# A change to a kernel

A Trainium2 kernel in Tile. Each change is traced through the code before it is run; then its result is given, and at the end why.

## The reference

~~~python
import jax, jax.numpy as jnp
from jax import lax
import numpy as np
D_MODEL = 2048
BATCH = 1
SEQ = 256
DEPTH = 2
HEAD_DIM = 128
ATTN_WIDTH = D_MODEL // 2
N_Q_HEADS = ATTN_WIDTH // HEAD_DIM
N_KV_HEADS = max(1, N_Q_HEADS // 4)
GQA_GROUP = N_Q_HEADS // N_KV_HEADS
KV_WIDTH = N_KV_HEADS * HEAD_DIM
WINDOW = 128
BLOCK = 128
GMLP_WIDTH = D_MODEL - ATTN_WIDTH
GMLP_HEAD_DIM = 128
N_GMLP_HEADS = GMLP_WIDTH // GMLP_HEAD_DIM
CHUNK = 128
IN_WIDTH = ATTN_WIDTH + 2 * KV_WIDTH + 2 * GMLP_WIDTH
D_FF = 5632
CONV_WIDTH = 3
ROPE_THETA = 10000.0
EPS = 1e-6
MASK_VALUE = -1e30
kernel_name = "hybrid_window_gqa_sgu_convffn_encoder"
def rms_norm(x, g):
    xf = x.astype(jnp.float32)
    y = xf * lax.rsqrt(jnp.mean(xf * xf, axis=-1, keepdims=True) + EPS)
    return (y * g.astype(jnp.float32)).astype(x.dtype)
def layer_norm(x, g, b):
    xf = x.astype(jnp.float32)
    mu = jnp.mean(xf, axis=-1, keepdims=True)
    xc = xf - mu
    y = xc * lax.rsqrt(jnp.mean(xc * xc, axis=-1, keepdims=True) + EPS)
    return (y * g.astype(jnp.float32) + b.astype(jnp.float32)).astype(x.dtype)
def rope_tables(seq):
    inv_freq = ROPE_THETA ** (-jnp.arange(0, HEAD_DIM, 2, dtype=jnp.float32) / HEAD_DIM)
    ang = jnp.arange(seq, dtype=jnp.float32)[:, None] * inv_freq[None, :]
    return jnp.cos(ang), jnp.sin(ang)
def apply_rope(x, cos, sin):
    xf = x.astype(jnp.float32)
    x1, x2 = jnp.split(xf, 2, axis=-1)
    c = cos[None, :, None, :]
    s = sin[None, :, None, :]
    return jnp.concatenate([x1 * c - x2 * s, x2 * c + x1 * s], axis=-1).astype(x.dtype)
def banded_window_attention(q, k, v, sink):
    B, S, _, D = q.shape
    nb = S // BLOCK
    qb = q.reshape(B, nb, BLOCK, N_KV_HEADS, GQA_GROUP, D)
    def band(t):
        tp = jnp.pad(t, ((0, 0), (BLOCK, BLOCK), (0, 0), (0, 0)))
        tp = tp.reshape(B, nb + 2, BLOCK, N_KV_HEADS, D)
        return jnp.concatenate([tp[:, :-2], tp[:, 1:-1], tp[:, 2:]], axis=2)
    kb, vb = band(k), band(v)
    s = jnp.einsum('bnqhgd,bnkhd->bnhgqk', qb, kb).astype(jnp.float32) * (D ** -0.5)
    blk = jnp.arange(nb)[:, None, None]
    q_pos = blk * BLOCK + jnp.arange(BLOCK)[None, :, None]
    k_pos = blk * BLOCK - BLOCK + jnp.arange(3 * BLOCK)[None, None, :]
    valid = (jnp.abs(k_pos - q_pos) <= WINDOW) & (k_pos >= 0) & (k_pos < S)
    s = jnp.where(valid[None, :, None, None], s, MASK_VALUE)
    sk = sink.astype(jnp.float32).reshape(N_KV_HEADS, GQA_GROUP)[None, None, :, :, None, None]
    m = jnp.maximum(jnp.max(s, axis=-1, keepdims=True), sk)
    p = jnp.exp(s - m)
    probs = p / (jnp.sum(p, axis=-1, keepdims=True) + jnp.exp(sk - m))
    out = jnp.einsum('bnhgqk,bnkhd->bnqhgd', probs.astype(v.dtype), vb)
    return out.reshape(B, S, N_Q_HEADS * D)
def chunked_spatial_gating(u, v, ln_g, ln_b, w_s, b_s):
    B, S, _ = u.shape
    nc = S // CHUNK
    vn = layer_norm(v, ln_g, ln_b).reshape(B, nc, CHUNK, N_GMLP_HEADS, GMLP_HEAD_DIM)
    f = jnp.einsum('hpq,bcqhd->bcphd', w_s, vn) + b_s.T[None, None, :, :, None]
    return u * f.reshape(B, S, GMLP_WIDTH)
def depthwise_conv_centred(h, w, b):
    S = h.shape[1]
    half = CONV_WIDTH // 2
    hp = jnp.pad(h, ((0, 0), (half, half), (0, 0)))
    out = b
    for t in range(CONV_WIDTH):
        out = out + hp[:, t:t + S] * w[t]
    return out
def conv_gated_ffn(h, w_up, conv_w, conv_b, w_down):
    a = depthwise_conv_centred(h @ w_up, conv_w, conv_b)
    g, u = jnp.split(a, 2, axis=-1)
    return (jax.nn.silu(g) * u) @ w_down
def setup_inputs(seed: int = 0) -> dict:
    key = jax.random.key(seed)
    ks = jax.random.split(key, 20)
    f32 = jnp.float32
    nrm = lambda k, shape, scale: jax.random.normal(k, shape, f32) * scale
    res_scale = (2.0 * DEPTH) ** -0.5
    return {
        "x": jax.random.normal(ks[0], (BATCH, SEQ, D_MODEL), f32),
        "norm1_g": 1.0 + nrm(ks[1], (DEPTH, D_MODEL), 0.02),
        "w_in": nrm(ks[2], (DEPTH, D_MODEL, IN_WIDTH), D_MODEL ** -0.5),
        "q_norm_g": 1.0 + nrm(ks[3], (DEPTH, HEAD_DIM), 0.02),
        "k_norm_g": 1.0 + nrm(ks[4], (DEPTH, HEAD_DIM), 0.02),
        "sink": nrm(ks[5], (DEPTH, N_Q_HEADS), 0.5),
        "sgu_ln_g": 1.0 + nrm(ks[6], (DEPTH, GMLP_WIDTH), 0.02),
        "sgu_ln_b": nrm(ks[7], (DEPTH, GMLP_WIDTH), 0.02),
        "w_s": nrm(ks[8], (DEPTH, N_GMLP_HEADS, CHUNK, CHUNK), 0.5 * CHUNK ** -0.5),
        "b_s": 1.0 + nrm(ks[9], (DEPTH, N_GMLP_HEADS, CHUNK), 0.02),
        "attn_out_g": 1.0 + nrm(ks[10], (DEPTH, ATTN_WIDTH), 0.02),
        "sgu_out_g": 1.0 + nrm(ks[11], (DEPTH, GMLP_WIDTH), 0.02),
        "w_o": nrm(ks[12], (DEPTH, D_MODEL, D_MODEL), D_MODEL ** -0.5 * res_scale),
        "norm2_g": 1.0 + nrm(ks[13], (DEPTH, D_MODEL), 0.02),
        "w_up": nrm(ks[14], (DEPTH, D_MODEL, 2 * D_FF), D_MODEL ** -0.5),
        "conv_w": nrm(ks[15], (DEPTH, CONV_WIDTH, 2 * D_FF), CONV_WIDTH ** -0.5),
        "conv_b": nrm(ks[16], (DEPTH, 2 * D_FF), 0.01),
        "w_down": nrm(ks[17], (DEPTH, D_FF, D_MODEL), D_FF ** -0.5 * res_scale),
    }
def reference(x, norm1_g, w_in, q_norm_g, k_norm_g, sink, sgu_ln_g, sgu_ln_b, w_s, b_s,
              attn_out_g, sgu_out_g, w_o, norm2_g, w_up, conv_w, conv_b, w_down):
    B, S, _ = x.shape
    cos, sin = rope_tables(S)
    splits = [ATTN_WIDTH, ATTN_WIDTH + KV_WIDTH, ATTN_WIDTH + 2 * KV_WIDTH,
              ATTN_WIDTH + 2 * KV_WIDTH + GMLP_WIDTH]
    for l in range(DEPTH):
        h = rms_norm(x, norm1_g[l])
        q, k, v, gu, gv = jnp.split(h @ w_in[l], splits, axis=-1)
        q = apply_rope(rms_norm(q.reshape(B, S, N_Q_HEADS, HEAD_DIM), q_norm_g[l]), cos, sin)
        k = apply_rope(rms_norm(k.reshape(B, S, N_KV_HEADS, HEAD_DIM), k_norm_g[l]), cos, sin)
        v = v.reshape(B, S, N_KV_HEADS, HEAD_DIM)
        attn = banded_window_attention(q, k, v, sink[l])
        sgu = chunked_spatial_gating(jax.nn.gelu(gu), jax.nn.gelu(gv),
                                     sgu_ln_g[l], sgu_ln_b[l], w_s[l], b_s[l])
        mixed = jnp.concatenate([rms_norm(attn, attn_out_g[l]), rms_norm(sgu, sgu_out_g[l])], axis=-1)
        x = x + mixed @ w_o[l]
        x = x + conv_gated_ffn(rms_norm(x, norm2_g[l]), w_up[l], conv_w[l], conv_b[l], w_down[l])
    return x
_drawn_inputs = setup_inputs
def setup_inputs(seed=0):
    import zlib
    import numpy as np
    out = dict(_drawn_inputs(seed))
    spreads = {}
    factors = {'norm1_g': 3.239,
     'q_norm_g': 8.0,
     'k_norm_g': 8.0,
     'sink': 8.0,
     'sgu_ln_g': 8.0,
     'sgu_ln_b': 8.0,
     'b_s': 7.399,
     'attn_out_g': 6.052,
     'sgu_out_g': 6.297,
     'norm2_g': 5.563,
     'conv_b': 8.0}
    for name, (base, spread) in spreads.items():
        noise = np.random.default_rng([zlib.crc32(name.encode()), seed]).standard_normal(out[name].shape)
        drawn = base * np.exp(spread * noise) if base else spread * noise
        out[name] = __import__('jax').numpy.asarray(drawn.astype(out[name].dtype))
    for name, factor in factors.items():
        out[name] = (out[name] * factor).astype(out[name].dtype)
    return out
~~~

## The kernel

This version passes the check below.

~~~python
from contextlib import ExitStack
import concourse.bass as bass
import concourse.tile as tile
from concourse import mybir
from concourse.masks import make_identity
from concourse._compat import with_exitstack
F32 = mybir.dt.float32
F32R = mybir.dt.float32r
AF = mybir.ActivationFunctionType
ALU = mybir.AluOpType
AX = mybir.AxisListType
P = 128
D = 2048
SEQ = 256
DEPTH = 2
DFF = 5632
HD = 128
NQ = 8
EPS = 1e-6
MASKED = -1e30
NK = D // P
NF = DFF // P
W = 512
KB = 4
UW = 256
UB = 8
AHEAD = 100000
WARM = 9
C_N1, C_AG, C_SG, C_N2, C_CW = 0, 16, 24, 32, 48
N_COL = 48 + 4 * 2 * NF
R_QG, R_KG, R_SINK, R_LG, R_LB, R_BS = 0, 128, 256, 264, 264 + 1024, 264 + 2048
@with_exitstack
def encoder(ctx: ExitStack, tc: tile.TileContext, xT, x, w_in, w_gu, w_o, w_up, w_down, wsT, pcol, prow, rope, out):
    nc = tc.nc
    pool = lambda name, bufs, **kw: ctx.enter_context(tc.tile_pool(name=name, bufs=bufs, **kw))
    const = pool("const", 1)
    lay = pool("lay", 2)
    slots = pool("slots", 43)
    rowp = pool("rowp", 4)
    evp = pool("evp", 4)
    rawp = pool("rawp", 3)
    hip = pool("hip", 4)
    lop = pool("lop", 4)
    scr = pool("scr", 4)
    small = pool("small", 2)
    mmp = pool("mmp", 3, space=bass.MemoryType.PSUM)
    tpp = pool("tpp", 2, space=bass.MemoryType.PSUM)
    def sl(shape, dt=F32):
        return slots.tile(shape, dt, tag="sl", name="sl")
    def row(tag):
        return rowp.tile([P, W], F32, tag=tag, name=tag)
    def ev():
        return evp.tile([P, 2, SEQ], F32, tag="ev", name="ev")
    def sc(shape):
        return scr.tile(shape, F32, tag="sc", name="sc")
    def st(shape, tag):
        return small.tile(shape, F32, tag=tag, name=tag)
    def mm():
        return mmp.tile([P, 2, W], F32, tag="mm", name="mm")
    def tp(shape):
        return tpp.tile(shape, F32, tag="tp", name="tp")
    xr = const.tile([P, 2, D], F32, tag="xr", name="xr")
    def urgent():
        return tc.high_priority(offset=AHEAD)
    def load_first(dst, src):
        tc.keep_in_program_order(nc.sync.dma_start(dst, src))
    with urgent():
        pc = lay.tile([P, N_COL], F32, tag="pc", name="pc")
        nc.scalar.dma_start(pc[:, :C_CW], pcol[0, :, :C_CW])
    ones = const.tile([P, P], F32, tag="ones", name="ones")
    with urgent():
        nc.vector.memset(ones, 1.0)
        warm = tp([P, P])
        for _ in range(WARM):
            nc.tensor.matmul(warm, ones, ones, start=True, stop=True)
        xs = [sl([P, 2, SEQ]) for _ in range(2)]
        first_raws = [rawp.tile([P, 4 * W], F32, tag="raw", name="raw") for _ in range(2)]
        for k in range(KB):
            load_first(xs[k // 2][:, k % 2, :], xT[:, k, :])
            load_first(first_raws[0][:, k * W : (k + 1) * W], w_in[0, 2, :, k * W : (k + 1) * W])
        for k in range(KB):
            load_first(first_raws[1][:, k * W : (k + 1) * W], w_in[0, 0, :, k * W : (k + 1) * W])
    mhalf = const.tile([P, 8], F32, tag="mhalf", name="mhalf")
    nc.scalar.activation(mhalf, ones[:, :8], AF.Copy, scale=-0.5)
    def lo_part(lo, part, hi):
        nc.vector.tensor_tensor(out=lo, in0=part, in1=hi.bitcast(F32), op=ALU.subtract)
    def split_weights(src, loaded=None, later=None):
        n = src.shape[-1]
        with urgent():
            raw = loaded
            if raw is None:
                raw = rawp.tile([P, 4 * W], F32, tag="raw", name="raw")
                nc.sync.dma_start(raw[:, :n], src)
            step = 2 * W if loaded is None else W
            his, los = [], []
            for h in range(0, n, 2 * W):
                hi = hip.tile([P, 2 * W], F32R, tag="hi", name="hi")
                lo = lop.tile([P, 2 * W], F32R, tag="lo", name="lo") if later is None else None
                for a in range(0, 2 * W, step):
                    part = raw[:, h + a : h + a + step]
                    cs = slice(a, a + step)
                    nc.scalar.activation(hi[:, cs], part, AF.Copy)
                    if later is None:
                        lo_part(lo[:, cs], part, hi[:, cs])
                    else:
                        later.append((part, hi[:, cs]))
                his.append(hi)
                los.append(lo)
        return his, los
    def split_later(later):
        los = []
        with urgent():
            for part, hi in later:
                lo = lop.tile([P, 2 * W], F32R, tag="lo", name="lo")
                lo_part(lo, part, hi)
                los.append(lo)
        return los
    def latest(engine=mybir.EngineType.PE):
        return next(i for i in reversed(nc.cur_bb.bb.instructions) if i.engine == engine)
    waiting = []
    def let_in():
        while waiting:
            with tc.issue_after(latest()), urgent():
                waiting.pop(0)()
    def rows_by_cols(ps, acts, src, first, last, raw=None, apart=False):
        his, los = split_weights(src, raw)
        def product(m, kk, part):
            cs = slice(kk % 2 * W, (kk % 2 + 1) * W)
            w = (his if part < 2 else los)[kk // 2][:, cs]
            nc.tensor.matmul(
                ps[m], acts[kk][:, part % 2, m * P : (m + 1) * P], w,
                start=first and kk == 0 and part == 0, stop=last and kk == KB - 1 and part == 2,
            )
        if apart:
            for m in range(2):
                for kk in range(KB):
                    for part in range(3):
                        product(m, kk, part)
            return
        for kk in range(KB):
            for m in range(2):
                product(m, kk, 0)
                product(m, kk, 1)
            for m in range(2):
                product(m, kk, 2)
            if kk == 1:
                let_in()
    def unit(acts, w):
        ps = mm()
        his, los = [], []
        for b in range(0, NK, UB):
            h, lo = split_weights(w[:, b * UW : (b + UB) * UW])
            his += h
            los += lo
        def tile_of(tiles, k, i):
            c = k % KB * UW + i * P
            return tiles[k // KB][:, c : c + P]
        for k in range(NK):
            for i in range(2):
                x1 = acts[k].rearrange("p a b -> p (a b)")
                nc.tensor.matmul(ps[:, i, :], tile_of(his, k, i), x1, start=k == 0, stop=False)
            if k == 5:
                let_in()
        for i in range(2):
            for k in range(NK):
                nc.tensor.matmul(
                    ps[:, i, :SEQ], tile_of(los, k, i), acts[k][:, 0, :], start=False, stop=k == NK - 1
                )
        return ps
    def pair(acts, ws):
        pss, his, los, later = [mm(), mm()], [], [], []
        for n, w in enumerate(ws):
            hs = []
            for b in range(0, len(acts), UB):
                h, lo = split_weights(w[:, b * UW : (b + UB) * UW], later=later if n else None)
                hs += h
                los += lo if n == 0 else []
            for k in range(len(acts)):
                for i in range(2):
                    c = k % KB * UW + i * P
                    x1 = acts[k].rearrange("p a b -> p (a b)")
                    nc.tensor.matmul(pss[n][:, i, :], hs[k // KB][:, c : c + P], x1, start=k == 0, stop=False)
        for n in range(2):
            los = split_later(later) if n else los
            for k in range(len(acts)):
                for i in range(2):
                    c = k % KB * UW + i * P
                    nc.tensor.matmul(
                        pss[n][:, i, :SEQ], los[k // KB][:, c : c + P], acts[k][:, 0, :], start=False, stop=k == len(acts) - 1
                    )
        return pss
    def joined(ps):
        with urgent():
            rest = ev()
            nc.scalar.copy(rest, ps[:, :, SEQ:])
            s = ev()
            nc.vector.tensor_tensor(out=s, in0=ps[:, :, :SEQ], in1=rest, op=ALU.add)
        return s
    def split_act(src, g):
        t = sl([P, 2, SEQ], F32R)
        nc.scalar.activation(t[:, 0, :], src, AF.Copy, scale=g)
        nc.vector.scalar_tensor_tensor(
            out=t[:, 1, :], in0=src, scalar=g, in1=t[:, 0, :].bitcast(F32), op0=ALU.mult, op1=ALU.subtract
        )
        return t
    def split_plain(src):
        t = sl([P, 2, SEQ], F32R)
        nc.scalar.activation(t[:, 0, :], src, AF.Copy)
        nc.vector.tensor_tensor(out=t[:, 1, :], in0=src, in1=t[:, 0, :].bitcast(F32), op=ALU.subtract)
        return t
    def parts(src, shape):
        hi, lo = sl(shape, F32R), sl(shape, F32R)
        nc.scalar.activation(hi, src, AF.Copy)
        nc.vector.tensor_tensor(out=lo, in0=src, in1=hi.bitcast(F32), op=ALU.subtract)
        return hi, lo
    def matmul3(out, a, b, start=True, stop=True):
        nc.tensor.matmul(out, a[0], b[0], start=start, stop=False)
        nc.tensor.matmul(out, a[0], b[1], start=False, stop=False)
        nc.tensor.matmul(out, a[1], b[0], start=False, stop=stop)
    def add_squares(acc, src, first):
        if first:
            nc.scalar.activation(acc, src, AF.Square)
        else:
            junk = sc([P, 2, SEQ])
            nc.scalar.activation(junk, src, AF.Square)
            nc.vector.tensor_tensor(out=acc, in0=acc, in1=junk, op=ALU.add)
    def inv_rms(sums, n, tag, width, r=None):
        v = st([P, width], tag + "v")
        nc.vector.tensor_scalar(v, sums, 1.0 / n, EPS, op0=ALU.mult, op1=ALU.add)
        r = st([P, width], tag + "r") if r is None else r
        nc.gpsimd.tensor_tensor(out=r, in0=v, in1=mhalf[:, :width], op=ALU.pow)
        return r
    def inv_rms_cols(acc, n, tag):
        nc.vector.tensor_tensor(out=acc[:, 0, :], in0=acc[:, 0, :], in1=acc[:, 1, :], op=ALU.add)
        got = st([P, 2], tag + "r")
        def turned():
            t = tp([P, 2, P])
            for m in range(2):
                nc.tensor.transpose(t[:, m, :], acc[:, 0, m * P : (m + 1) * P], ident)
            v = st([P, 2], tag + "s")
            nc.vector.tensor_reduce(out=v, in_=t, axis=AX.X, op=ALU.add)
            inv_rms(v, n, tag, 2, got)
        waiting.append(turned)
        return got
    def sum_squares(ssq, c):
        for m in range(2):
            junk = sc([P, W])
            nc.scalar.activation(junk, xr[:, m, c * W : (c + 1) * W], AF.Square, accum_out=ssq[:, m, c : c + 1])
    def inv_rms_rows(ssq, tag):
        v = st([P, 2], tag + "s")
        nc.vector.tensor_reduce(out=v, in_=ssq, axis=AX.X, op=ALU.add)
        return inv_rms(v, D, tag, 2)
    def as_rows(r):
        rb = lay.tile([P, SEQ], F32, tag="rb", name="rb")
        def turned():
            t = tp([P, SEQ])
            for m in range(2):
                nc.tensor.transpose(t[:, m * P : (m + 1) * P], r[:, m : m + 1].to_broadcast([P, P]), ident)
            nc.scalar.copy(rb, t)
        waiting.append(turned)
        return rb
    def layer_params(l, eng):
        pc = lay.tile([P, N_COL], F32, tag="pc", name="pc")
        eng.dma_start(pc[:, :C_CW], pcol[l, :, :C_CW])
        return pc
    def layer_params_rest(l, pc, eng):
        qk = lay.tile([P, 264], F32, tag="qk", name="qk")
        eng.dma_start(qk, prow[l : l + 1, 0:264].partition_broadcast(P))
        eng.dma_start(pc[:, C_CW:], pcol[l, :, C_CW:])
        return qk
    def rope_tables(qk, ropes):
        tabs = []
        for g0 in (R_QG, R_KG):
            t = sl([P, 2, 2, HD])
            for m in range(2):
                nc.vector.tensor_tensor(out=t[:, 0, m, :], in0=ropes[:, 0, m, :], in1=qk[:, g0 : g0 + HD], op=ALU.mult)
                for a, b in ((0, 64), (64, 0)):
                    nc.vector.tensor_tensor(
                        out=t[:, 1, m, a : a + 64],
                        in0=ropes[:, 1, m, a : a + 64],
                        in1=qk[:, g0 + b : g0 + b + 64],
                        op=ALU.mult,
                    )
            tabs.append(t)
        nsink = lay.tile([P, NQ], F32, tag="nsink", name="nsink")
        nc.vector.tensor_scalar_mul(nsink, qk[:, R_SINK : R_SINK + NQ], -1.0)
        return tabs, nsink
    def gating_tables(l):
        ws = [sl([P, 4, P]) for _ in range(2)]
        for i in range(2):
            nc.sync.dma_start(ws[i], wsT[l, :, 4 * i : 4 * i + 4, :])
        rows = []
        for r0 in (R_LG, R_LB, R_BS):
            for i in range(2):
                t = sl([P, W])
                nc.sync.dma_start(t, prow[l : l + 1, r0 + i * W : r0 + (i + 1) * W].partition_broadcast(P))
                rows.append(t)
        return ws, rows
    def rotate(rows, m, nh, tab):
        v = rows.rearrange("p (h d) -> p h d", d=HD)
        a = sl([P, nh, HD])
        nc.vector.tensor_tensor(
            out=a, in0=v, in1=tab[:, 0, m, :].unsqueeze(1).to_broadcast([P, nh, HD]), op=ALU.mult
        )
        b = sl([P, nh, HD])
        for lo, hi in ((0, 64), (64, 0)):
            nc.vector.tensor_tensor(
                out=b[:, :, lo : lo + 64],
                in0=v[:, :, hi : hi + 64],
                in1=tab[:, 1, m, lo : lo + 64].unsqueeze(1).to_broadcast([P, nh, 64]),
                op=ALU.mult,
            )
        nc.vector.tensor_tensor(out=a, in0=a, in1=b, op=ALU.add)
        return a
    def head_squares(rows, nh, ms):
        sq = sc([P, nh * HD])
        nc.scalar.activation(sq, rows, AF.Square)
        nc.vector.tensor_reduce(out=ms, in_=sq.rearrange("p (h d) -> p h d", d=HD), axis=AX.X, op=ALU.add)
    def gained(tiles, g0, pc):
        return [split_act(t[:, i, :], pc[:, g0 + 2 * j + i : g0 + 2 * j + i + 1]) for j, t in enumerate(tiles) for i in range(2)]
    def attend(g, ps, r, kT, v, tab, qk, nsink, acc, pc, outs):
        ms = st([P, 2, 4], "qms")
        rot = []
        for m in range(2):
            q = row("q")
            with urgent():
                nc.scalar.activation(q, ps[:, m, :], AF.Copy, scale=r[:, m : m + 1])
            head_squares(q, 4, ms[:, m, :])
            rot.append(rotate(q, m, 4, tab))
        qr = inv_rms(ms.rearrange("p a b -> p (a b)"), HD, "q", 8)
        qs = st([P, 8], "qs")
        nc.vector.tensor_scalar_mul(qs, qr, HD**-0.5)
        yield
        qT = []
        for h in range(0, 4, 2):
            t = tp([P, 2, SEQ])
            for i in range(2):
                for m in range(2):
                    nc.tensor.transpose(t[:, i, m * P : (m + 1) * P], rot[m][:, h + i, :], ident)
            pq = parts(t, [P, 2, SEQ])
            qT += [[v[:, i, :] for v in pq] for i in range(2)]
        yield
        nmx = st([P, 4, 2], "nmx")
        scores = []
        for h in range(4):
            t = tp([P, 2, SEQ])
            s = sl([P, 2, SEQ])
            for m in range(2):
                matmul3(t[:, m, :], [v[:, m * P : (m + 1) * P] for v in qT[h]], [v[:, g, :] for v in kT])
            for m in range(2):
                nc.vector.scalar_tensor_tensor(
                    out=s[:, m, :],
                    in0=t[:, m, :],
                    scalar=qs[:, 4 * m + h : 4 * m + h + 1],
                    in1=mask[:, m, :],
                    op0=ALU.mult,
                    op1=ALU.add,
                )
            nc.vector.tensor_reduce(out=nmx[:, h, :], in_=s, axis=AX.X, op=ALU.max, negate=True)
            scores.append(s)
        sink = qk[:, R_SINK + 4 * g : R_SINK + 4 * g + 4].unsqueeze(2).to_broadcast([P, 4, 2])
        nsk = nsink[:, 4 * g : 4 * g + 4].unsqueeze(2).to_broadcast([P, 4, 2])
        nm = st([P, 4, 2], "nm")
        nc.vector.tensor_tensor(out=nm, in0=nmx, in1=nsk, op=ALU.min)
        es = st([P, 4, 2], "es")
        nc.vector.tensor_tensor(out=es, in0=nm, in1=sink, op=ALU.add)
        rs = st([P, 4, 2], "rs")
        for h in range(4):
            for m in range(2):
                nc.scalar.activation(
                    scores[h][:, m, :], scores[h][:, m, :], AF.Exp, bias=nm[:, h, m : m + 1], accum_out=rs[:, h, m : m + 1]
                )
        nc.scalar.activation(es, es, AF.Exp)
        nc.vector.tensor_tensor(out=rs, in0=rs, in1=es, op=ALU.add)
        rec = st([P, 4, 2], "rec")
        nc.vector.reciprocal(rec, rs)
        for pr in range(2):
            yield
            for i in range(2):
                h = 2 * pr + i
                for m in range(2):
                    nc.vector.tensor_scalar_mul(scores[h][:, m, :], scores[h][:, m, :], rec[:, h, m : m + 1])
            pT = []
            for b in range(2):
                t = tp([P, 2, SEQ])
                for i in range(2):
                    for m in range(2):
                        nc.tensor.transpose(
                            t[:, i, m * P : (m + 1) * P], scores[2 * pr + i][:, m, b * P : (b + 1) * P], ident
                        )
                pT.append(parts(t.rearrange("p a b -> p (a b)"), [P, W]))
            t = tp([P, W])
            for b in range(2):
                matmul3(t, [w[:, g * HD : (g + 1) * HD] for w in v[b]], pT[b], b == 0, b == 1)
            o = sl([P, 2, SEQ])
            nc.scalar.copy(o.rearrange("p a b -> p (a b)"), t)
            add_squares(acc, o, g == 0 and pr == 0)
            outs.extend(gained([o], C_AG + 4 * g + 2 * pr, pc))
        yield
    qk = None
    ident = const.tile([P, P], F32, tag="ident", name="ident")
    make_identity(nc, ident)
    mask = const.tile([P, 2, SEQ], F32, tag="mask", name="mask")
    nc.gpsimd.memset(mask, 0.0)
    nc.gpsimd.affine_select(
        out=mask[:, 0, P:], in_=mask[:, 0, P:], compare_op=ALU.is_ge, fill=MASKED,
        base=0, pattern=[[-1, P]], channel_multiplier=1,
    )
    nc.gpsimd.affine_select(
        out=mask[:, 1, :P], in_=mask[:, 1, :P], compare_op=ALU.is_ge, fill=MASKED,
        base=0, pattern=[[1, P]], channel_multiplier=-1,
    )
    params = (pc, qk)
    hT = []
    def next_rows(c, gain, pcs):
        def turned():
            for j in (2 * c, 2 * c + 1):
                t = tp([P, 2, SEQ])
                for i in range(2):
                    for m in range(2):
                        nc.tensor.transpose(
                            t[:, i, m * P : (m + 1) * P], xr[:, m, (2 * j + i) * P : (2 * j + i + 1) * P], ident
                        )
                for i in range(2):
                    g = gain + 2 * j + i
                    hT.append(split_act(t[:, i, :], pcs[:, g : g + 1]))
        waiting.append(turned)
    def first_rows(b):
        with urgent():
            for j in (2 * b, 2 * b + 1):
                if b:
                    t = sl([P, 2, SEQ])
                    nc.sync.dma_start(t, xT[:, 2 * j : 2 * j + 2, :])
                else:
                    t = xs[j]
                for i in range(2):
                    c = C_N1 + 2 * j + i
                    hT.append(split_act(t[:, i, :], pc[:, c : c + 1]))
    def residual(ps, c, r=None):
        with urgent():
            for m in range(2):
                to = xr[:, m, c * W : (c + 1) * W]
                if r is None:
                    nc.vector.tensor_tensor(out=to, in0=ps[m], in1=to, op=ALU.add)
                else:
                    nc.vector.scalar_tensor_tensor(
                        out=to, in0=ps[m], scalar=r[:, m : m + 1], in1=to, op0=ALU.mult, op1=ALU.add
                    )
    ssq = st([P, 2, 4], "ssq")
    NB = NK // KB
    for l in range(DEPTH):
        pc, qk = params
        acts = hT
        def in_rows(ps, c, b):
            src = w_in[l, c, :, b * KB * W : (b + 1) * KB * W]
            raw = first_raws.pop(0) if l == 0 and first_raws else None
            rows_by_cols(ps, acts[b * KB : b * KB + KB], src, b == 0, b == NB - 1, raw)
        psk, psq = mm(), mm()
        for b in range(NB):
            if l == 0:
                first_rows(b)
                with tc.issue_after(latest(mybir.EngineType.Activation)):
                    if b == 1:
                        ropes = const.tile([P, 2, 2, HD], F32, tag="ropes", name="ropes")
                        nc.scalar.dma_start(ropes, rope)
                        qk = layer_params_rest(0, pc, nc.scalar)
                    if b == 2:
                        for m in range(2):
                            nc.scalar.dma_start(xr[:, m, :], x[:, m, :])
            if b == NB - 1:
                if l == 0:
                    for c in range(4):
                        sum_squares(ssq, c)
                tabs, nsink = rope_tables(qk, ropes)
                r1 = inv_rms_rows(ssq, "x")
            in_rows([psk[:, m, :] for m in range(2)], 2, b)
            if l == 0:
                in_rows([psq[:, m, :] for m in range(2)], 0, b)
        r1b = as_rows(r1)
        if l:
            for b in range(NB):
                in_rows([psq[:, m, :] for m in range(2)], 0, b)
        acca = sl([P, 2, SEQ])
        atts = []
        kms = st([P, 2, 2], "kms")
        kv = []
        for m in range(2):
            t = sl([P, W])
            with urgent():
                nc.scalar.activation(t, psk[:, m, :], AF.Copy, scale=r1[:, m : m + 1])
            head_squares(t[:, : 2 * HD], 2, kms[:, m, :])
            kv.append(t)
        rk = inv_rms(kms.rearrange("p a b -> p (a b)"), HD, "k", 4)
        krot = []
        for m in range(2):
            a = rotate(kv[m][:, : 2 * HD], m, 2, tabs[1])
            nc.vector.tensor_tensor(
                out=a, in0=a, in1=rk[:, 2 * m : 2 * m + 2].unsqueeze(2).to_broadcast([P, 2, HD]), op=ALU.mult
            )
            krot.append(a)
        vs = [parts(kv[m][:, 2 * HD :], [P, 2 * HD]) for m in range(2)]
        kT = []
        def turned_keys():
            t = tp([P, 2, SEQ])
            for h in range(2):
                for m in range(2):
                    nc.tensor.transpose(t[:, h, m * P : (m + 1) * P], krot[m][:, h, :], ident)
            kT.extend(parts(t, [P, 2, SEQ]))
        def chunk(c, steps):
            t = mm()
            ps = [t[:, m, :] for m in range(2)]
            for b in range(NB):
                in_rows(ps, c, b)
                for step in steps[b]:
                    step()
            return t
        def group_steps(g, ps):
            it = attend(g, ps, r1, kT, vs, tabs[0], qk, nsink, acca, pc, atts)
            return lambda: next(it)
        first = group_steps(0, psq)
        first()
        ps = chunk(1, [[turned_keys], [first], [], [first]] if l else [[], [], [turned_keys], [first]])
        second = group_steps(1, ps)
        second()
        ws, lrows = gating_tables(l)
        vn = []
        stats = st([P, 2, 2, 6], "bns")
        for i in range(2):
            between = [[[first], [first, second], [first], [second]], [[], [second], [], [second]]]
            if l:
                between[0] = [[first], [second], [first], [second]]
            ps = chunk(3 + i, between[i])
            for m in range(2):
                t = row("vn")
                with urgent():
                    nc.scalar.activation(t, ps[:, m, :], AF.Copy, scale=r1[:, m : m + 1])
                nc.scalar.activation(t, t, AF.Gelu_apprx_tanh)
                nc.vector.bn_stats(out=stats[:, m, i, :], in_=t)
                vn.append(t)
        mv = st([P, 2, 2], "mv")
        for m in range(2):
            nc.vector.bn_aggr(out=mv[:, m, :], in_=stats[:, m, :, :])
        var = st([P, 2], "lnv")
        nc.vector.tensor_scalar_add(var, mv[:, :, 1], EPS)
        rstd = st([P, 2], "lnr")
        nc.gpsimd.tensor_tensor(out=rstd, in0=var, in1=mhalf[:, :2], op=ALU.pow)
        r1b2 = r1b.unsqueeze(1).to_broadcast([P, 2, SEQ])
        sg, fs = [], []
        def gated(u):
            s = joined(unit(acts, w_gu[l, u]))
            with urgent():
                nc.vector.tensor_tensor(out=s, in0=s, in1=r1b2, op=ALU.mult)
                t = sl([P, 2, SEQ])
                nc.scalar.activation(t, s, AF.Gelu_apprx_tanh)
            sg.append(t)
        def spatial(u):
            i, a = u // 2, 2 * (u % 2)
            f = tp([P, 2, SEQ])
            for h in range(2):
                for m in range(2):
                    nc.tensor.matmul(
                        f[:, h, m * P : (m + 1) * P],
                        vn[2 * i + m][:, (a + h) * P : (a + h + 1) * P],
                        ws[i][:, a + h, :],
                        start=True,
                        stop=True,
                    )
            s = sl([P, 2, SEQ])
            bs = lrows[4 + i].rearrange("p (h q) -> p h q", q=P)
            for m in range(2):
                ms = slice(m * P, (m + 1) * P)
                nc.vector.tensor_tensor(out=s[:, :, ms], in0=f[:, :, ms], in1=bs[:, a : a + 2, :], op=ALU.add)
            fs.append(s)
        accs = sl([P, 2, SEQ])
        for i in range(2):
            for m in range(2):
                t = vn[2 * i + m]
                nc.vector.tensor_scalar(t, t, mv[:, m, 0:1], rstd[:, m : m + 1], op0=ALU.subtract, op1=ALU.mult)
                nc.vector.tensor_tensor(out=t, in0=t, in1=lrows[i], op=ALU.mult)
                nc.vector.tensor_tensor(out=t, in0=t, in1=lrows[2 + i], op=ALU.add)
        def gate(u):
            with urgent():
                nc.vector.tensor_tensor(out=sg[u], in0=sg[u], in1=fs[u], op=ALU.mult)
                add_squares(accs, sg[u], u == 0)
        gated(0)
        ra = inv_rms_cols(acca, D // 2, "a")
        gated(1)
        for u in range(2):
            spatial(u)
            gate(u)
        gated(2)
        for u in range(2, 4):
            spatial(u)
        gate(2)
        gated(3)
        gate(3)
        with urgent():
            gates = gained(sg, C_SG, pc)
        hT = []
        ssq = st([P, 2, 4], "ssq")
        def out_rows(half, c, r):
            t = mm()
            ps = [t[:, m, :] for m in range(2)]
            for b in range(2):
                src = w_o[l, c, :, (half * 2 + b) * KB * W : (half * 2 + b + 1) * KB * W]
                rows_by_cols(ps, (atts, gates)[half][b * KB : b * KB + KB], src, b == 0, b == 1)
            residual(ps, c, r)
        for c in range(4):
            if c == 2:
                rs = inv_rms_cols(accs, D // 2, "s")
            out_rows(0, c, ra)
        for c in range(4):
            out_rows(1, c, rs)
            next_rows(c, C_N2, pc)
            sum_squares(ssq, c)
        acts2 = hT
        r2b2 = []
        more = l + 1 < DEPTH
        if more:
            pc1 = layer_params(l + 1, nc.sync)
            params = (pc1, layer_params_rest(l + 1, pc1, nc.sync))
        def convolved(ps, ch):
            s = joined(ps)
            nc.vector.tensor_tensor(out=s, in0=s, in1=r2b2[0], op=ALU.mult)
            t = sc([P, 2, SEQ])
            for i in range(2):
                col = lambda j: pc[:, C_CW + j * 2 * NF + ch + i : C_CW + j * 2 * NF + ch + i + 1]
                nc.scalar.activation(t[:, i, :], s[:, i, :], AF.Identity, bias=col(3), scale=col(1))
                nc.vector.scalar_tensor_tensor(
                    out=t[:, i, 1:], in0=s[:, i, : SEQ - 1], scalar=col(0), in1=t[:, i, 1:], op0=ALU.mult, op1=ALU.add
                )
                nc.vector.scalar_tensor_tensor(
                    out=t[:, i, : SEQ - 1], in0=s[:, i, 1:], scalar=col(2), in1=t[:, i, : SEQ - 1], op0=ALU.mult, op1=ALU.add
                )
            return t
        for f0, f1 in ((0, 24), (24, NF)):
            ys = []
            for f in range(f0, f1, 2):
                y = sl([P, 2, SEQ])
                if f == 0:
                    ps = unit(acts2, w_up[l, f // 2])
                    r2b2.append(as_rows(inv_rms_rows(ssq, "y")).unsqueeze(1).to_broadcast([P, 2, SEQ]))
                    ps2 = unit(acts2, w_up[l, NF // 2])
                else:
                    ps, ps2 = pair(acts2, [w_up[l, f // 2], w_up[l, (NF + f) // 2]])
                nc.scalar.activation(y, convolved(ps, f), AF.Silu)
                t = convolved(ps2, NF + f)
                nc.vector.tensor_tensor(out=y, in0=y, in1=t, op=ALU.mult)
                for i in range(2):
                    ys.append(split_plain(y[:, i, :]))
            last = f1 == NF
            if last and more:
                hT = []
                ssq = st([P, 2, 4], "ssq")
            for c in range(4):
                end = last and not more and c == 3
                ps = [tp([P, W]) for _ in range(2)] if end else (lambda t: [t[:, m, :] for m in range(2)])(mm())
                for k in range(f0, f1, KB):
                    src = w_down[l, c, :, k * W : (k + KB) * W]
                    rows_by_cols(ps, ys[k - f0 : k - f0 + KB], src, k == f0, k + KB == f1, None, end and k + KB == f1)
                if not (last and not more):
                    residual(ps, c)
                    if last:
                        next_rows(c, C_N1, params[0])
                        sum_squares(ssq, c)
                    continue
                for m in range(2):
                    step = W // 2 if end and m else W
                    for a in range(0, W, step):
                        to = xr[:, m, c * W + a : c * W + a + step]
                        with urgent():
                            nc.vector.tensor_tensor(out=to, in0=ps[m][:, a : a + step], in1=to, op=ALU.add)
                        (nc.scalar if end and a else nc.sync).dma_start(out[:, m, c * W + a : c * W + a + step], to)
def kernel(x, norm1_g, w_in, q_norm_g, k_norm_g, sink, sgu_ln_g, sgu_ln_b, w_s, b_s,
           attn_out_g, sgu_out_g, w_o, norm2_g, w_up, conv_w, conv_b, w_down):
    import numpy as np
    import concourse.bacc as bacc
    from concourse.bass_utils import run_bass_kernel_spmd
    a = lambda v: np.asarray(v)
    L = DEPTH
    def blocks(w, n):
        w = w.reshape(L, -1, P, w.shape[2] // n, n).transpose(0, 3, 2, 1, 4)
        return np.ascontiguousarray(w.reshape(L, w.shape[1], P, -1))
    def cols(v):
        return a(v).reshape(L, -1, P).transpose(0, 2, 1)
    wi = a(w_in)
    NG = 3 * W
    xf = a(x).reshape(SEQ, D)
    arrays = {
        "xT": np.ascontiguousarray(xf.T.reshape(NK, P, SEQ).transpose(1, 0, 2)),
        "x": np.ascontiguousarray(xf.reshape(2, P, D).transpose(1, 0, 2)),
        "w_in": blocks(np.concatenate([wi[:, :, :NG], wi[:, :, NG + D // 2 :]], axis=2), W),
        "w_gu": blocks(wi[:, :, NG : NG + D // 2], UW),
        "w_o": blocks(a(w_o), W),
        "w_up": blocks(a(w_up), UW),
        "w_down": blocks(a(w_down), W),
        "wsT": np.ascontiguousarray(a(w_s).transpose(0, 3, 1, 2)),
        "pcol": np.ascontiguousarray(
            np.concatenate(
                [cols(norm1_g), cols(attn_out_g), cols(sgu_out_g), cols(norm2_g), cols(conv_w), cols(conv_b)], axis=2
            )
        ),
        "prow": np.ascontiguousarray(
            np.concatenate(
                [a(q_norm_g), a(k_norm_g), a(sink), a(sgu_ln_g), a(sgu_ln_b), a(b_s).reshape(L, -1)], axis=1
            )
        ),
    }
    freq = (10000.0 ** (-np.arange(0, HD, 2, dtype=np.float64) / HD)).astype(np.float32)
    ang = (np.arange(SEQ, dtype=np.float32)[:, None] * freq[None, :]).astype(np.float64)
    cos, sin = np.cos(ang).astype(np.float32), np.sin(ang).astype(np.float32)
    rope = np.stack([np.concatenate([cos, cos], 1), np.concatenate([-sin, sin], 1)])
    arrays["rope"] = np.ascontiguousarray(rope.reshape(2, 2, P, HD).transpose(2, 0, 1, 3))
    nc = bacc.Bacc("TRN2", target_bir_lowering=False, num_devices=1)
    args = [
        nc.dram_tensor(f"in_{n}", v.shape, mybir.dt.from_np(v.dtype), kind="ExternalInput").ap() for n, v in arrays.items()
    ]
    out = nc.dram_tensor("out_x", (P, 2, D), F32, kind="ExternalOutput").ap()
    with tile.TileContext(nc) as tc:
        encoder(tc, *args, out)
    r = run_bass_kernel_spmd(nc, [{f"in_{n}": v for n, v in arrays.items()}], core_ids=[0])
    return np.ascontiguousarray(np.asarray(r.results[0]["out_x"]).transpose(1, 0, 2)).reshape(x.shape)
~~~

## The check

Each version is built for the chip and then run in the instruction-level simulator with its race detector on. The run must end, and the outputs must be finite and agree with the reference within bounds. A version can fail by a data race, a semaphore race, a deadlock, NaN or inf, wrong values, a read of memory that it has not written, or a refusal by the build. The simulator fills memory that was never written with NaN and refuses most reads of bytes that still belong to an earlier tile. Tile gives a tile its slot at its first write; tiles of one tag take their slots in the order in which the code first writes them, while other ready work may be reordered; a deadlock over slots is found when the kernel is built.

## Change 1, to the kernel above

~~~diff
--- before.py
+++ after.py
@@ -348,15 +348,16 @@
             for m in range(2):
                 matmul3(t[:, m, :], [v[:, m * P : (m + 1) * P] for v in qT[h]], [v[:, g, :] for v in kT])
             for m in range(2):
-                nc.vector.scalar_tensor_tensor(
+                nc.vector.tensor_tensor_reduce(
                     out=s[:, m, :],
                     in0=t[:, m, :],
-                    scalar=qs[:, 4 * m + h : 4 * m + h + 1],
                     in1=mask[:, m, :],
-                    op0=ALU.mult,
-                    op1=ALU.add,
+                    scale=qs[:, 4 * m + h : 4 * m + h + 1],
+                    scalar=-3e38,
+                    op0=ALU.add,
+                    op1=ALU.max,
+                    accum_out=nmx[:, h, m : m + 1],
                 )
-            nc.vector.tensor_reduce(out=nmx[:, h, :], in_=s, axis=AX.X, op=ALU.max, negate=True)
             scores.append(s)
         sink = qk[:, R_SINK + 4 * g : R_SINK + 4 * g + 4].unsqueeze(2).to_broadcast([P, 4, 2])
         nsk = nsink[:, 4 * g : 4 * g + 4].unsqueeze(2).to_broadcast([P, 4, 2])
~~~

### Trace

1. The diff, in order.
 - In `attend`, in the `h`/`m` loop, `scalar_tensor_tensor` becomes `tensor_tensor_reduce`. It reads `t[:, m, :]` (PSUM, tag "tp", [128, 256]), `mask[:, m, :]` and a [128, 1] column of `qs`. It writes `s[:, m, :]` (tag "sl") and now `nmx[:, h, m : m + 1]`.
 - The `tensor_reduce(... op=ALU.max, negate=True)` over `s` into `nmx[:, h, :]` is removed. No pool, tag or shape changes.

2. Are the operands reachable? VectorE has one tensor input from PSUM (`t`) and one from SBUF (`mask`), which fits the rule in the Trainium skill's PSUM page of at most one PSUM tensor input. The output `s` and the accumulator column are fp32 in SBUF. The column of `qs` is a [128, 1] fp32 pointer, written by `tensor_scalar_mul(qs, qr, HD**-0.5)` before the first `yield`. Whether this builder takes a pointer as `scale=` is not printed, and the Trainium skill does not say. This stays an open risk of refusal.

3. Who writes `nmx`? Its shape is [128, 4, 2].
 - h=0: m=0 writes column (0,0), m=1 writes (0,1).
 - h=2: (2,0) and (2,1).
 - h=3: (3,0) and (3,1).
 All eight columns are written before `tensor_tensor(out=nm, in0=nmx, in1=nsk, op=ALU.min)`. No unwritten read follows. The reader is on the same engine, and Tile tracks the accumulator write as an operand; the semaphores come from there.

4. Slots: `s = sl([P, 2, SEQ])` has its first write at the new m=0 instruction instead of the old one, at the same place in order. `t` is still last read by the m=1 instruction. The removed reduce read only `s`, so no slot release depended on it alone. No cycle arises here.

5. Does the position of `scale` matter? The old value was `t * qs + mask`. The new one is either `t * qs + mask` or `(t + mask) * qs`. For unmasked keys `mask` is 0, so both give `t * qs`. For masked keys, -1e30 times a positive `qs` remains a huge negative number in the second form, though `t` is absorbed; Exp gives 0 under a bias of moderate size. So `s` is sound under either reading.

6. Is the seed harmless? `scalar=-3e38` lies inside the fp32 range and below any score, so `op1=ALU.max` over 256 keys yields the row maximum. The question of the seed closes.

7. What sign does `nmx` hold? The removed line carried `negate=True`, so `nmx` was -max. The new call has `op1=ALU.max` and nothing that negates, so `nmx` is +max. The consumers are unchanged: `nsk` is -sink, and `nm = min(nmx, nsk)`. Formerly that was min(-max, -sink) = -max(max, sink). Now it is min(+max, -sink), which is at most -sink.

8. Numbers for `scores[h][:, m, :]` in `AF.Exp, bias=nm[:, h, m : m + 1]`. The inputs scale `q_norm_g` and `k_norm_g` by 8, so normalised q and k have elements of size about 8. A dot over 128 elements has a spread of about 64 * 11.3 = 724, and after `HD**-0.5` about 64. The maximum over 256 keys is often 150 to 190. `sink` has spread 0.5 * 8 = 4, so -sink lies roughly within ±12.
 With max 170 and sink 4: correct bias -170, exponents at most 0. New bias min(170, -4) = -4, largest exponent 166. fp32 exp overflows above about 88.7, so the element becomes inf.

9. Does inf reach the output? `accum_out=rs[...]` sums to inf; `rs + es` is inf; `reciprocal(rec, rs)` gives 0. Then `tensor_scalar_mul(scores..., rec...)` computes inf * 0 = NaN. It goes through the transpose and `parts` (hi NaN, lo NaN) into `matmul3`, `o`, `acca` and the residual. Other heads and rows behave alike: 8 heads by 256 queries, most with a maximum above 100. A row with maximum under 88 would be finite; since numerator and denominator use the same shift, it would even be right.

10. `es = nm + sink`: formerly sink - max(...), at most 0. Now it is at most 0 as well, since `nm` is at most -sink. This term is finite; the overflow comes from the scores alone.

11. Weighing. The lost negation is certain on every schedule and yields inf in the first layer's first `attend`, then NaN in `out`. A build refusal over the pointer `scale` would come earlier, but no printed line establishes it. The forecast is that the version builds and fails by inf/NaN at the Exp activation.

Verdict before the run: it produces NaN or inf (chance of passing: 3 in 100).

### Result

The version produced NaN or inf.

~~~text
NonfiniteError: dt.float32@sl_840_set:[[512, 128], [1, 256]]_acted has 1883 nonfinite elements, 5.7464599609375%
~~~

## Trying a fix

Step 7 found the lost negation. `sl_840` is one 128 by 256 half of `scores`, written by `AF.Exp`; 1883 of its 32768 elements, 5.746%, are nonfinite because `nmx` holds +max. The repair must supply -max before `nm` is formed.

~~~diff
--- before.py
+++ after.py
@@ -362,4 +362,5 @@
         sink = qk[:, R_SINK + 4 * g : R_SINK + 4 * g + 4].unsqueeze(2).to_broadcast([P, 4, 2])
         nsk = nsink[:, 4 * g : 4 * g + 4].unsqueeze(2).to_broadcast([P, 4, 2])
+        nc.vector.tensor_scalar_mul(nmx, nmx, -1.0)
         nm = st([P, 4, 2], "nm")
         nc.vector.tensor_tensor(out=nm, in0=nmx, in1=nsk, op=ALU.min)
~~~

Negating all eight `nmx` columns once restores min(-max, -sink), so every exponent is at most about 0. The 5.7% share fits scores of spread 64, so `s` appears scaled. The open risk is that the accumulator takes its maximum before `scale`; then the shift would be too large, the sums would vanish and NaN would return. The in-place multiply adds no tile or slot and is ordered by its operand. Chance of passing: 87 in 100.

The patched version passed the check.

The run confirms that restoring the sign in `nmx` is enough and, in the simulator, that the accumulator takes its maximum after `scale`, which closes the forecast's open risk; the patched version was not run on a chip. The patch cures the fault and keeps the fused reduction. It gives up only one small VectorE instruction per group. Taking the maximum of `nmx` and `sink`, then negating it into `nm`, would also do.

## Why change 1 failed

The rule that decides the case is softmax's shift: numerator and denominator must share one shift that keeps every exponent below overflow and the sum above zero. The kernel, before the change, and the reference's `m` meet it with minus the larger of the row maximum and the sink as the bias of `AF.Exp`. Before the change, `negate=True` protected these lines by giving the `ALU.min` with `nsk` two negatives. By the code, a chip would use the same wrong shift; what its Exp gives past the overflow limit was not run.

The trace in hindsight. The trace's forecast named the right cause. Step 7 decided it, by setting the removed `negate=True` beside the unchanged `op=ALU.min`; step 8 gave the size, about 64 after scaling. One side remark in step 9 is too broad: a row with maximum under 88 is not always finite, because the exponent is the score plus `nm`. With maximum 86 and sink -8, `nm` is 8 and the exponent 94 overflows. The forecast does not rest on it. Step 3 lists six columns, and the code writes all eight as it says.

Step 2 left open whether the builder takes a pointer as `scale=`. The failing version ran as far as the nonfinite tile, so it does. The patched version keeps the same call with its seed and operand order, which supports the conclusions of steps 5 and 6 for the simulator. Step 9's path from inf to NaN in `out` was not run, because the check stopped at an `sl` tile.

To carry over. When a separate reduction is fused into the instruction that produces its input, compare every option of the removed call, such as `negate=True`, with what its consumers expect. For a softmax shift, put the test's score range against exp's overflow limit.
